# A change to a kernel

A Trainium2 kernel in raw Bass. Each change is traced through the code before it is run; then its result is given, and at the end why.

## The inputs

From the reference program:

~~~python
D_MODEL = 2048
BATCH = 1
SEQ = 256
DEPTH = 1
CHUNK = 64
EPS = 1e-6
ATTN_WIDTH = D_MODEL // 2
HEAD_DIM = 64
N_Q_HEADS = ATTN_WIDTH // HEAD_DIM
N_KV_HEADS = max(1, N_Q_HEADS // 8)
Q_PER_KV = N_Q_HEADS // N_KV_HEADS
WINDOW = 128
WINDOW_CHUNKS = max(1, WINDOW // CHUNK)
KEY_BLOCK = WINDOW_CHUNKS * CHUNK
RET_WIDTH = D_MODEL - ATTN_WIDTH
RET_HEAD_DIM = 256
N_RET_HEADS = RET_WIDTH // RET_HEAD_DIM
D_FF = 4 * D_MODEL
KV_WIDTH = N_KV_HEADS * HEAD_DIM
IN_COLS = ATTN_WIDTH + 2 * KV_WIDTH + 4 * RET_WIDTH
N_MOD = 6
kernel_name = "hybrid_swa_sink_retention_block"
_drawn_inputs = setup_inputs
def setup_inputs(seed: int = 0) -> dict:
    key = jax.random.key(seed)
    ks = jax.random.split(key, 16)
    f32 = jnp.float32
    nrm = lambda k, shape, s: jax.random.normal(k, shape, f32) * s
    return {
        "x": nrm(ks[0], (BATCH, SEQ, D_MODEL), 1.0),
        "c": nrm(ks[1], (BATCH, D_MODEL), 1.0),
        "w_ada": nrm(ks[2], (DEPTH, D_MODEL, N_MOD * D_MODEL), 0.5 * D_MODEL ** -0.5),
        "b_ada": nrm(ks[3], (DEPTH, N_MOD * D_MODEL), 0.01),
        "g_mix": 1.0 + nrm(ks[4], (DEPTH, D_MODEL), 0.02),
        "w_in": nrm(ks[5], (DEPTH, D_MODEL, IN_COLS), D_MODEL ** -0.5),
        "beta_attn": 1.0 + nrm(ks[6], (DEPTH, ATTN_WIDTH), 0.02),
        "sinks": nrm(ks[7], (DEPTH, N_Q_HEADS), 1.0),
        "g_ret": 1.0 + nrm(ks[8], (DEPTH, RET_WIDTH), 0.02),
        "w_out": nrm(ks[9], (DEPTH, D_MODEL, D_MODEL), D_MODEL ** -0.5),
        "g_ffn": 1.0 + nrm(ks[10], (DEPTH, D_MODEL), 0.02),
        "w1": nrm(ks[11], (DEPTH, D_MODEL, D_FF), D_MODEL ** -0.5),
        "w2": nrm(ks[12], (DEPTH, D_FF, D_MODEL), D_FF ** -0.5),
        "g_final": 1.0 + nrm(ks[13], (D_MODEL,), 0.02),
    }
def setup_inputs(seed=0):
    import zlib
    import numpy as np
    out = dict(_drawn_inputs(seed))
    spreads = {}
    factors = {'b_ada': 2.878,
     'g_mix': 5.408,
     'beta_attn': 25.723,
     'sinks': 8.0,
     'g_ret': 38.336,
     'g_ffn': 18.901,
     'g_final': 7.88}
    for name, (base, spread) in spreads.items():
        noise = np.random.default_rng([zlib.crc32(name.encode()), seed]).standard_normal(out[name].shape)
        drawn = base * np.exp(spread * noise) if base else spread * noise
        out[name] = __import__('jax').numpy.asarray(drawn.astype(out[name].dtype))
    for name, factor in factors.items():
        out[name] = (out[name] * factor).astype(out[name].dtype)
    return out
~~~

## The kernel

This version passes the check below. Parts that the changes do not touch are left out, as marked.

~~~python
from contextlib import ExitStack
import numpy as np
import concourse.bass as bass
from concourse import mybir
F32 = mybir.dt.float32
F32R = mybir.dt.float32r
ACT = mybir.ActivationFunctionType
ALU = mybir.AluOpType
AX_X = mybir.AxisListType.X
P = 128
D = 2048
T = 256
TT = T // P
KT = D // P
# ... lines 15 to 17 left out
ATTN = D // 2
RET_HEAD = 256
RET_HEADS = (D - ATTN) // RET_HEAD
PAIRS = ATTN // P
FF = 4 * D
EPS = 1e-6
G = 2048
STAGES = 4
SLOTS = 6
FEAT_COLS = 256
TOK_COLS = 512
STRIPS = D // TOK_COLS
Q0 = 0
KV0 = ATTN
QR0 = ATTN + 2 * KV_COLS
# ... lines 33 to 39 stand in the diff
KV_JOB = ("feat", KV0)
Q_JOBS = [("wide", Q0 + TOK_COLS * n) for n in range(2)]
QK_JOBS = [("wide", QR0 + TOK_COLS * n) for n in range(4)]
GR_JOBS = [("tok", GR0 + TOK_COLS * n) for n in range(2)]
VR_JOBS = [("tok", VR0 + TOK_COLS * n) for n in range(2)]
def over(jobs, k0, nk):
    return [(kind, c0, k0, nk) for kind, c0 in jobs]
JOBS = over([KV_JOB] + Q_JOBS + QK_JOBS + GR_JOBS[:1] + VR_JOBS, *SEGMENTS[0])
J_A = len(JOBS)
JOBS += over([KV_JOB], *SEGMENTS[1]) + over(GR_JOBS[1:], 0, 10) + over(Q_JOBS + QK_JOBS + GR_JOBS[:1] + VR_JOBS[:1], *SEGMENTS[1])
J_B = len(JOBS)
JOBS += over([KV_JOB] + Q_JOBS, *SEGMENTS[2]) + over(VR_JOBS[1:], 4, 12) + over(QK_JOBS + GR_JOBS + VR_JOBS[:1], *SEGMENTS[2])
J_BQ, J_BGR = J_B + 1, J_B + 8
J_OA = len(JOBS)
JOBS += [("out_attn", TOK_COLS * n, 0, KT // 2) for n in range(STRIPS)]
J_OR = len(JOBS)
JOBS += [("out_ret", TOK_COLS * n, KT // 2, KT // 2) for n in range(STRIPS)]
J_MLP = len(JOBS)
PIECES = {4: (4,), 6: (3, 3), 8: (4, 4), 10: (3, 3, 2, 2), 12: (3, 3, 3, 3)}
def pieces(j):
    kind, _, k0, nk = JOBS[j]
    sizes = (nk,) if kind == "feat" else PIECES[nk]
    return [(k0 + sum(sizes[:q]), n) for q, n in enumerate(sizes)]
N_GROUPS = [len(pieces(j)) for j in range(J_MLP)]
FIRST = [sum(N_GROUPS[:j]) for j in range(J_MLP + 1)]
LAST_GROUP = [f - 1 for f in FIRST[1:]]
FIRST_PART = [j < J_OA and JOBS[j][2] == 0 for j in range(J_MLP)]
# ... lines 67 to 92 stand in the diff
    return P * (t + 1)
def build(nc, x, c, w_ada, b_ada, g_mix, w_in, beta_attn, sinks, g_ret, w_out, g_ffn, w1, w2,
          g_final, consts, decay_in, out):
    with ExitStack() as ctx:
# ... lines 97 to 102 left out
        def sb(name, shape, dt, offset):
            return nc.alloc_sbuf_tensor_at(name, shape, dt, offset=offset)
        def sem(name):
            return ctx.enter_context(nc.semaphore(name))
        x_sb = sb("x_sb", [P, TT, D], F32, region(16))
        act_hl = sb("act_hl", [P, KT, 2 * T], F32R, region(32))
        y_at = region(32)
        xn_T = sb("xn_T", [P, KT, T], F32, y_at)
        xn2 = sb("xn2", [P, TT, D], F32, y_at + 16384)
# ... lines 112 to 117 stand in the diff
        stage = sb("stage", [P, SLOTS, G], F32, stage_at)
        gate_rows = sb("gate_rows", [P, 2, D], F32, stage_at + STAGES * G * 4)
        w_hi = sb("w_hi", [P, 2, G], F32R, region(16))
        w_lo = sb("w_lo", [P, 2, G], F32R, region(16))
        acc = sb("acc", [P, 2, D], F32, region(16))
        r_at = region(16)
        q_T = sb("q_T", [P, PAIRS, T], F32, r_at)
        v_ret = sb("v_ret", [P, 2, TT, TOK_COLS], F32, r_at + 8192)
        f_acc = sb("f_acc", [P, TT, D], F32, r_at)
        k_dup = sb("k_dup", [P, 2, T], F32, region(2))
        v_att = sb("v_att", [P, TT, KV_COLS], F32, region(1))
        p_at = region(6)
        tmp_at = region(3)
        probs = [sb("probs_even", [P, 768], F32, p_at), sb("probs_odd", [P, 768], F32, tmp_at)]
        probs_T = sb("probs_T", [P, 768], F32, p_at + 3072)
        diag = sb("diag", [P, TT, P], F32, p_at)
        decay = sb("decay", [P, RET_HEADS, 384], F32, p_at)
        tmp = sb("tmp", [P, 2, T], F32, tmp_at)
        vec_rows = sb("vec_rows", [64, P], F32, tmp_at)
        cst = sb("cst", [P, P + 384], F32, region(2))
        ident, dist = cst[:, 0:P], cst[:, P:P + 384]
        ones = sb("ones", [P, P], F32, region(0.5))
        small = sb("small", [P, 348], F32, region(348 / 256))
        assert place["at"] <= 229368
        vec_T = small[:, 0:64]
        scale1, shift1, scale2, shift2 = (small[:, 64 + 16 * n:80 + 16 * n] for n in range(4))
# ... lines 144 to 163 left out
        ps = ctx.enter_context(nc.psum_tensor("ps", [P, 4, 512], F32))
        vec_loaded, x_loaded, cst_loaded, sinks_loaded = map(sem, ("vec_loaded", "x_loaded", "cst_loaded", "sinks_loaded"))
        decay_loaded, gfin_loaded, out_stored = map(sem, ("decay_loaded", "gfin_loaded", "out_stored"))
        bias_loaded = [sem(f"bias_loaded{n}") for n in range(2)]
        stage_full = [sem(f"stage_full{n}") for n in range(SLOTS)]
        gate_rows_full = [sem(f"gate_rows_full{n}") for n in range(2)]
        hi_ready = sem("hi_ready")
        lo_ready = sem("lo_ready")
        group_used = sem("group_used")
        evacuated = sem("evacuated")
        cross_copied = sem("cross_copied")
        acc_zeroed, gate_rows_used, ones_set, inv_ready = map(
            sem, ("acc_zeroed", "gate_rows_used", "ones_set", "inv_ready"))
        vec_turned, vec_ready, mod_summed, mod_ready = map(sem, ("vec_turned", "vec_ready", "mod_summed", "mod_ready"))
        squares, normed, turned, turned_out = map(sem, ("squares", "normed", "turned", "turned_out"))
        h_ready, mod_hi, act_ready = map(sem, ("h_ready", "mod_hi", "act_ready"))
        kv_spread, kv_ready, scaled_keys = map(sem, ("kv_spread", "kv_ready", "scaled_keys"))
        scores_done, logits_ready, exp_done, probs_ready = map(sem, ("scores_done", "logits_ready", "exp_done", "probs_ready"))
        probs_turned, probs_T_ready, pv_done, att_hi, att_ready = map(
            sem, ("probs_turned", "probs_T_ready", "pv_done", "att_hi", "att_ready"))
        qk_done, qk_decayed, gate_silu, ret_done, ret_normed = map(
            sem, ("qk_done", "qk_decayed", "gate_silu", "ret_done", "ret_normed"))
        ret_turned, ret_hi, ret_ready = map(sem, ("ret_turned", "ret_hi", "ret_ready"))
        gate_spread, gate_copied, x_updated, hid_f32, hid_hi, hid_ready, act_out = map(
            sem, ("gate_spread", "gate_copied", "x_updated", "hid_f32", "hid_hi", "hid_ready", "act_out"))
        vec_step = sem("vec_step")
        out_ready = sem("out_ready")
# ... lines 191 to 196 stand in the diff
        w_in_v = w_in[0].rearrange("(k p) n -> p k n", p=P)
        w_out_v = w_out[0].rearrange("(k p) n -> p k n", p=P)
        w1_v = w1[0].rearrange("(k p) n -> p k n", p=P)
        w2_v = w2[0].rearrange("(k p) n -> p k n", p=P)
        x_v = x[0].rearrange("(t p) n -> p t n", p=P)
        out_v = out[0].rearrange("(t p) n -> p t n", p=P)
        def group_source(j, q):
            kind, c0, _, _ = JOBS[j]
            k, n = pieces(j)[q]
            w = w_out_v if j >= J_OA else w_in_v
            return w[:, k:k + n, c0:c0 + (FEAT_COLS if kind == "feat" else TOK_COLS)]
        def group_width(g):
            j = max(j for j in range(J_MLP) if FIRST[j] <= g)
            return pieces(j)[g - FIRST[j]][1] * (FEAT_COLS if JOBS[j][0] == "feat" else TOK_COLS)
        def tile_width(n):
            return 2 * SEGMENTS[n // KT][1] * P if n < 3 * KT else D
# ... lines 213 to 223 left out
        def result_of(j):
            kind, c0, _, _ = JOBS[j]
            if c0 == KV0:
                return k_dup[:, :, :]
            if c0 < KV0:
                return q_T[:, c0 // P:c0 // P + 4, :]
            if kind == "wide":
                return qk_ret[:, (c0 - QR0) // P:(c0 - QR0) // P + 4, :]
            if c0 < GR0:
                return v_ret[:, (c0 - VR0) // TOK_COLS, :, :]
            return gate[:, (c0 - GR0) // TOK_COLS, :, :]
        def pair_at(g, step):
            b, odd = divmod(g - step - FIRST[J_BQ] - 1, 2)
            return b if not odd and 0 <= b < PAIRS else None
        block = ctx.enter_context(nc.Block())
        @block.sync
        def _(sp):
            def load_group(src, slot, read):
                if not isinstance(read, int) or read > 0:
                    sp.wait_ge(lo_ready, read)
                dst = stage[:, slot, 0:src.shape[1] * src.shape[2]].rearrange("p (k n) -> p k n", k=src.shape[1])
                sp.dma_start(dst, src).then_inc(stage_full[slot], 16)
            sources = [group_source(j, q) for j in range(J_MLP) for q in range(N_GROUPS[j])]
            for i, (what, n) in enumerate(ITEMS):
# ... lines 248 to 255 stand in the diff
                load_group(src, i % SLOTS, i - SLOTS + 1)
                if (what, n) == ("group", G_OA + 3):
                    sp.wait_ge(pv_done, PAIRS)
                    sp.dma_start(decay[:, :, :], decay_in.rearrange("h p n -> p h n")).then_inc(decay_loaded, 16)
            def w1_groups(row, g0):
                for u in range(4):
                    src = w1_v[:, 8 * (u % 2):8 * (u % 2) + 8, bass.ds(row + FEAT_COLS * (u // 2), FEAT_COLS)]
# ... lines 263 to 267 left out
            def w2_block(s, g0, with_ada):
                def job(n, n_static):
                    if with_ada:
                        sp.wait_ge(gate_rows_used, s * 4 + (3 + n_static))
                        rows = w_ada_v[:, bass.ds(s * 4 + (4 + n_static), 1), GT2:GT2 + D].rearrange("p a n -> p (a n)")
                        sp.dma_start(gate_rows[:, n_static % 2, :], rows).then_inc(gate_rows_full[n_static % 2], 16)
                    for q in range(T_GROUPS):
                        src = w2_v[:, bass.ds(s * KT + 4 * q, 4), bass.ds(n * TOK_COLS, TOK_COLS)]
                        g = g0 + n * T_GROUPS + q
                        load_group(src, q % STAGES, PRE + g - STAGES + 1)
                if with_ada:
                    for n in range(STRIPS):
                        job(n, n)
                else:
                    with sp.Fori(0, STRIPS) as n:
                        job(n, None)
            def load_gate_rows(m):
                if m >= 2:
                    sp.wait_ge(gate_rows_used, m - 1)
                else:
                    sp.wait_ge(lo_ready, len(ITEMS))
                sp.dma_start(gate_rows[:, m % 2, :], w_ada[0, m * P:(m + 1) * P, GT2:GT2 + D]).then_inc(gate_rows_full[m % 2], 16)
# ... lines 290 to 310 left out
        def _(pool):
            zeroed, biased = 0, [0, 0]
            def load_bias(dst, col, a):
                pool.dma_start(dst, b_ada[0:1, col:col + dst.shape[1]]).then_inc(bias_loaded[a], 16)
# ... lines 315 to 320 left out
            def start_segment(s):
                a, (k0, nk) = ACC_OF[s], SEGMENTS[s]
# ... lines 323 to 328 left out
            def start_sum(u):
                col, a = MOD_UNITS[u]
                if col == GT2:
                    pool.wait_ge(gate_spread, STRIPS)
                else:
                    pool.wait_ge(mod_summed, u + 2)
                zero(a)
# ... lines 336 to 343 stand in the diff
            pool.wait_ge(act_ready, len(CHUNKS) + KT // 2)
            nc.gpsimd.memset(f_acc[:, :, :], 0.0).then_inc(f_zeroed, 1)
        @block.scalar
        def _(act):
            act.dma_start(vec_rows[V_MIX:V_MIX + KT, :], g_mix.rearrange("a (k p) -> (a k) p", p=P)).then_inc(vec_loaded, 16)
            act.dma_start(vec_rows[V_FFN:V_FFN + KT, :], g_ffn.rearrange("a (k p) -> (a k) p", p=P)).then_inc(vec_loaded, 16)
            act.dma_start(vec_rows[V_BETA:V_BETA + 8, :], beta_attn.rearrange("a (k p) -> (a k) p", p=P)).then_inc(vec_loaded, 16)
            act.dma_start(vec_rows[V_GRET:V_GRET + 8, :], g_ret.rearrange("a (k p) -> (a k) p", p=P)).then_inc(vec_loaded, 16)
            act.dma_start(vec_rows[V_C:V_C + KT, :], c.rearrange("a (k p) -> (a k) p", p=P)).then_inc(vec_loaded, 16)
            act.dma_start(cst[:, :], consts).then_inc(cst_loaded, 16)
            act.dma_start(x_sb[:, :, :], x_v).then_inc(x_loaded, 16)
            act.dma_start(sink_row, sinks.to_broadcast([P, 16])).then_inc(sinks_loaded, 16)
# ... lines 356 to 363 left out
            for r in range(8):
                act.wait_ge(turned, r + 1)
                nc.scalar.activation(xn_T[:, 2 * r:2 * r + 2, :], ps[:, r % 4, :].rearrange("p (k n) -> p k n", k=2),
                                     ACT.Copy).then_inc(turned_out, 1)
            def round_group(g, slot, ring, i_fill, width=G):
                act.wait_ge(stage_full[slot], 16 * i_fill)
                if not isinstance(g, int) or g >= 2:
                    act.wait_ge(group_used, g - 1)
                nc.scalar.activation(w_hi[:, ring, 0:width], stage[:, slot, 0:width], ACT.Copy).then_inc(hi_ready, 1)
            def static_group(g):
# ... lines 374 to 376 left out
                item = ITEM_OF_GROUP[g]
                round_group(g, item % SLOTS, g % 2, item // SLOTS + 1, group_width(g))
            def modulate(s):
                act.wait_ge(mod_ready, s + 1)
# ... lines 381 to 384 left out
            def modulated_head(s):
                for k, n in CHUNKS[CHUNKS_BEFORE[s]:CHUNKS_BEFORE[s + 1]]:
# ... lines 387 to 392 left out
            def copy_gate(n, spread):
# ... lines 394 to 396 left out
                nc.scalar.activation(tmp.rearrange("p a n -> p (a n)"), ps[:, n % 2, :], ACT.Copy).then_inc(gate_copied, 1)
# ... lines 398 to 408 left out
            def keep_part(j):
                act.wait_ge(group_used, FIRST[j + 1])
                if j and not FIRST_PART[j - 1]:
                    act.wait_ge(evacuated, j)
                if JOBS[j][1:2] == GR_JOBS[0][1:]:
                    act.wait_ge(act_ready, CHUNKS_BEFORE[1])
                if JOBS[j][1:2] == GR_JOBS[1][1:]:
                    act.wait_ge(act_ready, CHUNKS_BEFORE[2])
                nc.scalar.activation(result_of(j), psum_of(j), ACT.Copy).then_inc(evacuated, 1)
            def keep_attn_part(j):
                c0 = JOBS[j][1]
                act.wait_ge(group_used, FIRST[j + 1])
                act.wait_ge(evacuated, j)
                act.wait_ge(qk_done, RET_HEADS)
                nc.scalar.activation(y_part[:, :, c0:c0 + TOK_COLS], psum_of(j), ACT.Copy).then_inc(evacuated, 1)
# ... lines 424 to 440 left out
            def copy_probs_T(b):
# ... lines 442 to 444 left out
                nc.scalar.activation(probs_T[:, 256:768], ps[:, 2, :], ACT.Copy).then_inc(probs_T_ready, 1)
                nc.scalar.activation(probs_T[:, 0:256], ps[:, 3, 0:256], ACT.Copy).then_inc(probs_T_ready, 1)
            def attention_head(b):
                act.wait_ge(pv_done, b + 1)
                if b == 0:
                    act.wait_ge(group_used, G_B)
                nc.scalar.activation(act_hl[:, b, 0:T], ps[:, 3, 256:512], ACT.Copy, scale=vec_T[:, V_BETA + b:V_BETA + b + 1]).then_inc(att_hi, 1)
            def retention_head(h):
# ... lines 453 to 455 left out
                for e in range(2):
                    k = 2 * h + e
                    nc.scalar.activation(act_hl[:, PAIRS + k, 0:T], ps[:, h, e * T:(e + 1) * T], ACT.Copy,
                                         scale=vec_T[:, V_GRET + k:V_GRET + k + 1]).then_inc(ret_hi, 1)
# ... lines 460 to 498 left out
            act.wait_ge(mod_ready, 5)
# ... lines 500 to 502 left out
            for k in range(KT):
                if k % 2 == 0:
                    act.wait_ge(turned, 8 + k // 2 + 1)
                nc.scalar.activation(h2_T[:, k, :], ps[:, (k // 2) % 4, (k % 2) * T:(k % 2 + 1) * T], ACT.Identity,
                                     bias=shift2[:, k:k + 1], scale=scale2[:, k:k + 1]).then_inc(h_ready, 1)
            def fills(g0, u):
                return FILLS[u % STAGES] + (g0 - G_MLP + u) // STAGES + 1
            def hidden_cross(n, used, pair):
                if isinstance(n, int) and n == 0:
                    act.wait_ge(x_updated, TT * STRIPS)
# ... lines 513 to 568 left out
            act.wait_ge(gained, STRIPS - 1)
# ... lines 570 to 575 left out
        def _(pe):
            pe.wait_ge(vec_loaded, 80)
            pe.wait_ge(cst_loaded, 16)
            nc.tensor.transpose(ps[:, 0, 0:64], vec_rows[:, :], ident[0:64, 0:64]).then_inc(vec_turned, 1)
# ... lines 580 to 593 left out
            def turn_second(r):
                pe.wait_ge(x_normed, r // 2 + 1)
                if r >= 4:
                    pe.wait_ge(h_ready, KT + 2 * (r - 4) + 2)
# ... lines 598 to 602 left out
            def sum_mod(a, bank, col, chunks=KT):
                for k in range(chunks):
                    last = nc.tensor.matmul(ps[:, bank, col + k:col + k + 1], acc[:, a, k * P:(k + 1) * P], ones[:, 0:1], start=True, stop=True)
                last.then_inc(mod_summed, 1)
            pe.wait_ge(ones_set, 1)
            pe.wait_ge(turned_out, 8)
            pe.wait_ge(lo_ready, ITEM_OF_TILE[KT - 1] + 1)
            sum_mod(ACC_OF[0], 0, 0, 2 * SEGMENTS[0][1])
# ... lines 611 to 619 left out
            def feature_tile(kt, ring, pair):
# ... lines 621 to 623 left out
                for e in range(2):
                    ws = slice(kt % 8 * FEAT_COLS + e * P, kt % 8 * FEAT_COLS + (e + 1) * P)
                    last = nc.tensor.matmul(ps_job[:, 2 * pair + e, T:2 * T], w_lo[:, ring, ws], act_hl[:, kt, 0:T], start=False,
                                            stop=(kt == KT - 1))
                return last
            def wide_group(k0, n, ring, pair, first_group, last_group):
                for k in range(n):
                    a_hi, a_lo = act_hl[:, k0 + k, 0:T], act_hl[:, k0 + k, T:2 * T]
                    for e in range(4):
                        o = ps_job[:, 2 * pair + e // 2, e % 2 * T:(e % 2 + 1) * T]
                        ws = slice(k * TOK_COLS + e * P, k * TOK_COLS + (e + 1) * P)
# ... lines 635 to 643 left out
            def token_group(src, k0, ring, pair, first_group, last_group, rows_first=False, n=4):
                steps = [(k, t) for t in range(TT) for k in range(n)] if rows_first else [(k, t) for k in range(n) for t in range(TT)]
                for k, t in steps:
# ... lines 647 to 649 left out
                        wh = w_hi[:, ring, k * TOK_COLS:(k + 1) * TOK_COLS]
                        wl = w_lo[:, ring, k * TOK_COLS:(k + 1) * TOK_COLS]
# ... lines 652 to 657 left out
            def spread_kv():
                pe.wait_ge(evacuated, J_B + 1)
                for e in range(2):
                    for half in range(2):
                        last = nc.tensor.matmul(ps[half * 64:half * 64 + 64, 0, e * T:(e + 1) * T], ident[:, e * 64:e * 64 + 64],
                                                tmp[:, 0, :], start=True, stop=True, skip_group_check=True)
                last.then_inc(kv_spread, 1)
                for t in range(TT):
                    last = nc.tensor.transpose(ps[:, 1, t * P:(t + 1) * P], tmp[:, 1, t * P:(t + 1) * P], ident)
                last.then_inc(kv_spread, 1)
            def scores(b):
# ... lines 669 to 677 stand in the diff
                for t in range(TT):
                    nk = key_count(t)
                    for e in range(2):
                        last = nc.tensor.matmul(ps[:, e, P * t:P * t + nk], q_T[64 * e:64 * e + 64, b, t * P:(t + 1) * P],
                                                k_dup[64 * e:64 * e + 64, b // 4, 0:nk], start=True, stop=True)
                last.then_inc(scores_done, 1)
            def turn_probs(b):
# ... lines 685 to 690 stand in the diff
                        nc.tensor.transpose(ps[:, 2, e * 256 + m * P:e * 256 + (m + 1) * P], probs[b % 2][:, s], ident)
                for e in range(2):
                    last = nc.tensor.transpose(ps[:, 3, e * P:(e + 1) * P], probs[b % 2][:, e * P:(e + 1) * P], ident)
                last.then_inc(probs_turned, 1)
            def probs_values(b):
                pe.wait_ge(probs_T_ready, 2 * b + 2)
                kv = slice(64 * (b // 4), 64 * (b // 4) + 64)
                for e in range(2):
                    o = ps[64 * e:64 * e + 64, 3, 256:512]
                    nc.tensor.matmul(o[:, 0:P], v_att[:, 0, kv], probs_T[:, e * P:(e + 1) * P], start=True, stop=True)
                    for m in range(2):
# ... lines 702 to 707 stand in the diff
                        o = ps[:, h, 0:T] if m == 0 else ps[:, h, T:T + P]
                        last = nc.tensor.matmul(o, qk_ret[:, PAIRS + 2 * h + e, m * P:(m + 1) * P],
                                                qk_ret[:, 2 * h + e, m * P:T], start=(e == 0), stop=(e == 1))
                last.then_inc(qk_done, 1)
            def ret_values(h):
                v0, v1 = (v_ret[:, h // 2, t, (h % 2) * RET_HEAD:(h % 2 + 1) * RET_HEAD] for t in range(TT))
                nc.tensor.matmul(ps[:, h, 0:256], decay[:, h, 0:P], v0, start=True, stop=True)
                nc.tensor.matmul(ps[:, h, 256:512], decay[:, h, P:2 * P], v0, start=True, stop=False)
                nc.tensor.matmul(ps[:, h, 256:512], decay[:, h, 2 * P:3 * P], v1, start=False, stop=True).then_inc(ret_done, 1)
            def turn_ret(h):
                pe.wait_ge(ret_normed, h + 1)
                for e in range(2):
                    for t in range(TT):
                        last = nc.tensor.transpose(ps[:, h, e * T + t * P:e * T + (t + 1) * P],
                                                   gate[:, h // 2, t, (2 * (h % 2) + e) * P:(2 * (h % 2) + e + 1) * P], ident)
                last.then_inc(ret_turned, 1)
            def spread_gate(n, bank):
                nc.tensor.matmul(ps[:, bank, :], ones[:, :], acc[:, 1, n * 512:(n + 1) * 512], start=True, stop=True).then_inc(gate_spread, 1)
            for j in range(J_MLP):
                kind = JOBS[j][0]
                for q in range(N_GROUPS[j]):
                    g = FIRST[j] + q
                    k0, nk = pieces(j)[q]
                    pe.wait_ge(lo_ready, ITEM_OF_GROUP[g] + 1)
                    if q == 0 and jobs_out_before(j):
                        pe.wait_ge(evacuated, jobs_out_before(j))
                    if g in SEG_START:
                        pe.wait_ge(act_ready, CHUNKS_BEFORE[SEG_START.index(g) + 1])
                    if g == G_OA:
                        pe.wait_ge(att_ready, PAIRS // 2)
                    if g == G_OA + 1:
                        pe.wait_ge(att_ready, PAIRS)
# ... lines 740 to 743 left out
                    elif kind == "wide":
# ... lines 745 to 747 left out
                    if g in SUM_AFTER:
                        seg = SUM_AFTER.index(g)
                        pe.wait_ge(lo_ready, ITEM_OF_TILE[(seg + 1) * KT - 1] + 1)
                        sum_mod(ACC_OF[seg], 4 - 2 * seg, 0, 2 * SEGMENTS[seg][1])
                    if g == G_B + 1:
# ... lines 753 to 764 stand in the diff
                        pe.wait_ge(qk_decayed, RET_HEADS)
                        pe.wait_ge(evacuated, J_OA)
                        for h in range(RET_HEADS):
                            ret_values(h)
                    if g in (G_OA + 4, G_OA + 5):
                        turn_ret(2 * (g - G_OA - 4))
                        turn_ret(2 * (g - G_OA - 4) + 1)
                    if j >= J_OR - 1 and j < J_MLP - 1 and q == 1:
# ... lines 773 to 784 stand in the diff
                turn_second(r)
            for r in range(8):
                if r % 4 == 0:
                    pe.wait_ge(lo_ready, PRE + 1 + G_MLP + r // 4)
                if r == 0:
                    pe.wait_ge(evacuated, J_MLP - 1)
                pe.wait_ge(act_ready, len(CHUNKS) + r + 1)
# ... lines 792 to 797 left out
            def w1_job(g, j, jj):
                for q in range(2):
                    u = 2 * jj + q
                    pe.wait_ge(lo_ready, PRE + 1 + u + g)
# ... lines 802 to 808 left out
            def w2_block(g0, j0, blocks_done, last):
                for jj in range(STRIPS):
                    for q in range(T_GROUPS):
                        pe.wait_ge(lo_ready, PRE + 1 + 4 * jj + q + g0)
# ... lines 813 to 818 left out
                        token_group(hid_hl, 4 * q, q % 2, (PB + jj) % 2, q == 0, q == T_GROUPS - 1,
                                    last and jj == STRIPS - 1 and q == T_GROUPS - 1)
                        if last and q == 0:
                            if jj == 0:
                                pe.wait_ge(gate_rows_used, KT)
                            if jj >= 2:
                                pe.wait_ge(gate_copied, STRIPS + jj - 1)
# ... lines 826 to 833 left out
        def _(dve):
# ... lines 835 to 839 left out
            dve.wait_ge(vec_turned, 1)
            nc.vector.tensor_copy(vec_T, ps[:, 0, 0:64]).then_inc(vec_ready, 1)
            dve.wait_ge(vec_ready, 1)
            def sum_tile(n):
# ... lines 844 to 854 stand in the diff
                link(nc.vector.reciprocal(rstd, std))
                return refine(rstd, mean_sq, newton[:, 0:2])
            def refine(r, v, step):
                link(nc.vector.tensor_tensor(step, r, r, ALU.mult))
                link(nc.vector.scalar_tensor_tensor(out=step, in0=step, scalar=-0.5, in1=v, op0=ALU.mult, op1=ALU.mult))
                return nc.vector.scalar_tensor_tensor(out=r, in0=step, scalar=1.5, in1=r, op0=ALU.add, op1=ALU.mult)
            def make_diag():
                for t in range(TT):
                    last = nc.vector.tensor_scalar(diag[:, t, :], ident, rstd[:, t:t + 1], None, ALU.mult)
                    if t == 0:
                        link(last)
# ... lines 866 to 872 stand in the diff
                    make_diag()
                if n == 12:
                    dve.wait_ge(sinks_loaded, 16)
                    s4 = sink4.rearrange("p (b t e) -> p b t e", b=PAIRS, t=2)
                    n4 = nsink4.rearrange("p (b t e) -> p b t e", b=PAIRS, t=2)
# ... lines 878 to 880 left out
            def take_modulation(s):
                (k, nk), bank = SEGMENTS[s], (0, 2, 0)[s]
                dve.wait_ge(mod_summed, s + 1)
                link(nc.vector.tensor_copy(shift1[:, k:k + nk], ps[:, bank, 0:nk]))
                nc.vector.scalar_tensor_tensor(out=scale1[:, k:k + nk], in0=ps[:, bank, nk:2 * nk], scalar=1.0, in1=vec_T[:, V_MIX + k:V_MIX + k + nk],
                                               op0=ALU.add, op1=ALU.mult).then_inc(mod_ready, 1)
                dve.wait_ge(mod_ready, s + 1)
            def split_group(g, slot, ring, n_hi, width=G):
# ... lines 889 to 891 left out
                nc.vector.tensor_tensor(w_lo[:, ring, 0:width], stage[:, slot, 0:width], w_hi[:, ring, 0:width].bitcast(F32), ALU.subtract).then_inc(lo_ready, 1)
            split_group(0, ITEM_OF_GROUP[0] % SLOTS, 0, 1, group_width(0))
            take_modulation(0)
            dve.wait_ge(turned_out, 8)
            for k in range(SEGMENTS[0][1]):
                nc.vector.tensor_scalar(xn_T[:, k, :], xn_T[:, k, :], scale1[:, k:k + 1], shift1[:, k:k + 1],
                                        ALU.mult, ALU.add).then_inc(h_ready, 1)
            def modulated_tail(s):
                for i in range(CHUNKS_BEFORE[s], CHUNKS_BEFORE[s + 1]):
                    k, n = CHUNKS[i]
                    dve.wait_ge(mod_hi, i + 1)
                    nc.vector.tensor_tensor(act_hl[:, k:k + n, T:2 * T], xn_T[:, k:k + n, :], act_hl[:, k:k + n, 0:T].bitcast(F32),
                                            ALU.subtract).then_inc(act_ready, 1)
            modulated_tail(0)
            def sum_cross(dst, pair, crossed):
                dve.wait_ge(cross_copied, crossed)
# ... lines 908 to 916 stand in the diff
                        h = 2 * b + e
                        slope = 2.0 ** (-8.0 * (h + 1) / (2 * PAIRS))
                        last = nc.vector.scalar_tensor_tensor(out=probs[b % 2][:, at + e * nk:at + (e + 1) * nk], in0=dist[:, P * t:P * t + nk],
                                                              scalar=float(np.float32(slope)), in1=ps[:, e, P * t:P * t + nk],
                                                              op0=ALU.mult, op1=ALU.add)
# ... lines 922 to 933 left out
                nc.vector.tensor_tensor(d_sink, sink4[:, 4 * b:4 * b + 4], nmax, ALU.add).then_inc(logits_ready, 1)
            def invert_sums(b):
                dve.wait_ge(exp_done, 5 * b + 5)
                link(nc.vector.tensor_tensor(p_den, p_sum, p_sink, ALU.add))
                nc.vector.reciprocal(p_inv, p_den).then_inc(inv_ready, 1)
            def attention_tail(b):
                dve.wait_ge(att_hi, b + 1)
                nc.vector.scalar_tensor_tensor(out=act_hl[:, b, T:2 * T], in0=ps[:, 3, 256:512], scalar=vec_T[:, V_BETA + b:V_BETA + b + 1],
                                               in1=act_hl[:, b, 0:T].bitcast(F32), op0=ALU.mult, op1=ALU.subtract).then_inc(att_ready, 1)
            def group_stats():
                for h in range(RET_HEADS):
                    dve.wait_ge(ret_done, h + 1)
                    for t in range(TT):
                        i = 2 * h + t
                        steps[0] += 1
                        nc.vector.bn_stats(bn6[:, 6 * i:6 * i + 6], ps[:, h, t * 256:(t + 1) * 256]).then_inc(vec_step, 1)
# ... lines 950 to 954 left out
                nc.vector.tensor_scalar(gn_var, bn2.rearrange("p (i m) -> p i m", m=2)[:, :, 1], EPS, None, ALU.add).then_inc(var_ready, 1)
            def group_norm(h):
# ... lines 957 to 961 left out
                for t in range(TT):
# ... lines 963 to 965 left out
                    nc.vector.scalar_tensor_tensor(out=s, in0=ps[:, h, t * 256:(t + 1) * 256], scalar=bn2[:, 2 * i:2 * i + 1],
# ... lines 967 to 976 left out
            def retention_tail(h):
                dve.wait_ge(ret_hi, 2 * h + 2)
                for e in range(2):
                    k = 2 * h + e
                    nc.vector.scalar_tensor_tensor(out=act_hl[:, PAIRS + k, T:2 * T], in0=ps[:, h, e * T:(e + 1) * T],
                                                   scalar=vec_T[:, V_GRET + k:V_GRET + k + 1], in1=act_hl[:, PAIRS + k, 0:T].bitcast(F32),
                                                   op0=ALU.mult, op1=ALU.subtract).then_inc(ret_ready, 1)
            def gated_strip(part, n, spread):
# ... lines 985 to 993 left out
                link(nc.vector.tensor_tensor(x_sb[:, :, s], x_sb[:, :, s], part[:, :, s], ALU.add))
            def add_residual(part, n, j, pair, used, rows=None):
                s = slice(n * 512, (n + 1) * 512)
                gate_n = tmp.rearrange("p a n -> p (a n)")
                if rows is None:
                    dve.wait_ge(group_used, used)
                else:
                    dve.wait_ge(first_rows_done, rows)
                steps[0] += 1
                nc.vector.tensor_tensor(part[:, 0, s], ps_job[:, 2 * pair, :], gate_n, ALU.mult).then_inc(vec_step, 1)
                if rows is not None:
                    dve.wait_ge(vec_step, steps[0])
                    nc.vector.tensor_tensor(x_sb[:, 0, s], x_sb[:, 0, s], part[:, 0, s], ALU.add).then_inc(x_updated, 1)
                    dve.wait_ge(group_used, used)
                nc.vector.tensor_tensor(part[:, 1, s], ps_job[:, 2 * pair + 1, :], gate_n, ALU.mult).then_inc(evacuated, 1)
                if rows is None:
                    dve.wait_ge(vec_step, steps[0])
                    nc.vector.tensor_tensor(x_sb[:, 0, s], x_sb[:, 0, s], part[:, 0, s], ALU.add).then_inc(x_updated, 1)
                dve.wait_ge(evacuated, j + 1)
                nc.vector.tensor_tensor(x_sb[:, 1, s], x_sb[:, 1, s], part[:, 1, s], ALU.add).then_inc(x_updated, 1)
            def add_projected(n, j, pair):
                s = slice(n * 512, (n + 1) * 512)
                gate_n = tmp.rearrange("p a n -> p (a n)")
                dve.wait_ge(group_used, FIRST[j + 1])
                if n == 0:
                    dve.wait_ge(evacuated, J_OR)
                nc.vector.tensor_tensor(y_part[:, :, s], y_part[:, :, s], ps_job[:, 2 * pair:2 * pair + 2, :], ALU.add).then_inc(evacuated, 1)
# ... lines 1021 to 1028 left out
                nc.vector.tensor_tensor(x_sb[:, :, s], x_sb[:, :, s], y_part[:, :, s], ALU.add).then_inc(x_updated, TT)
            def take_out(j):
                kind, c0, k0, nk = JOBS[j]
                pair = j % 2
                if j == J_MLP - 1:
                    add_residual(y_part, STRIPS - 1, j, pair, FIRST[j + 1], 1)
# ... lines 1035 to 1038 left out
                dve.wait_ge(group_used, FIRST[j + 1])
                if FIRST_PART[j - 1]:
                    dve.wait_ge(evacuated, j)
                dst = tmp[:, :, :] if j == J_B else result_of(j)
                nc.vector.tensor_tensor(dst, psum_of(j), result_of(j), ALU.add).then_inc(evacuated, 1)
            for j in range(J_MLP):
# ... lines 1045 to 1052 stand in the diff
                        attention_tail(pair_at(g, 8))
                    if g - 2 in LAST_GROUP[J_A:J_OA] and not FIRST_PART[LAST_GROUP.index(g - 2)]:
                        take_out(LAST_GROUP.index(g - 2))
                    if g - 1 in LAST_GROUP[J_OR:]:
                        take_out(LAST_GROUP.index(g - 1))
# ... lines 1058 to 1061 left out
                    if pair_at(g, 4) is not None:
                        invert_sums(pair_at(g, 4))
                    if g == G_B + 3:
                        dve.wait_ge(kv_spread, 2)
                        nc.vector.tensor_copy(v_att[:, :, :], ps[:, 1, 0:256].rearrange("p (t n) -> p t n", t=2)).then_inc(kv_ready, 1)
                    if pair_at(g, 3) is not None:
                        logits(pair_at(g, 3))
                    if g == G_OA + 2:
                        dve.wait_ge(decay_loaded, 16)
                        for h in range(RET_HEADS):
                            dve.wait_ge(qk_done, h + 1)
                            nc.vector.tensor_tensor(decay[:, h, :], ps[:, h, 0:384], decay[:, h, :], ALU.mult).then_inc(qk_decayed, 1)
                    if g == G_OA + 3:
                        group_stats()
                    if g in (G_OA + 4, G_OA + 5):
                        group_norm(2 * (g - G_OA - 4))
                        group_norm(2 * (g - G_OA - 4) + 1)
                    if g in (G_OA + 6, G_OA + 7):
                        retention_tail(2 * (g - G_OA - 6))
# ... lines 1081 to 1086 stand in the diff
            split_group(G_MLP, 0, 0, G_MLP + 1)
            take_out(J_MLP - 1)
            dve.wait_ge(squares, 2 + 2 * STRIPS)
            link(nc.vector.tensor_reduce(bn2[:, 0:2], sq_sum.rearrange("p (t n) -> p t n", t=TT), AX_X, ALU.add))
# ... lines 1091 to 1099 left out
            def split_hidden(r):
                ks = slice(2 * r, 2 * r + 2)
                dve.wait_ge(h_ready, KT + 2 * r + 2)
                nc.vector.tensor_copy(act_hl[:, ks, 0:T], h2_T[:, ks, :]).then_inc(mod_hi, 1)
                dve.wait_ge(mod_hi, len(CHUNKS) + r + 1)
                nc.vector.tensor_tensor(act_hl[:, ks, T:2 * T], h2_T[:, ks, :], act_hl[:, ks, 0:T].bitcast(F32),
                                        ALU.subtract).then_inc(act_ready, 1)
# ... lines 1107 to 1124 left out
            def add_strip(jj, used, pair):
                s = slice(jj * 512, (jj + 1) * 512)
                dve.wait_ge(group_used, used)
                dve.wait_ge(f_zeroed, 1)
                nc.vector.tensor_tensor(f_acc[:, :, s], f_acc[:, :, s], ps_job[:, 2 * pair:2 * pair + 2, :], ALU.add).then_inc(evacuated, 1)
            def sum_gate_rows(slot, k, fill, summed):
                dve.wait_ge(gate_rows_full[slot], 16 * fill)
                if isinstance(summed, int) and summed == 0:
                    dve.wait_ge(bias_loaded[1], 96)
                else:
                    dve.wait_ge(gate_rows_used, summed)
                nc.vector.scalar_tensor_tensor(out=acc[:, 1, :], in0=gate_rows[:, slot, :], scalar=vec_T[:, bass.ds(V_C + k, 1)],
                                               in1=acc[:, 1, :], op0=ALU.mult, op1=ALU.add).then_inc(gate_rows_used, 1)
            def w1_two(n0, g0, j0, m, first=False):
                for jj in range(2):
                    for q in range(2):
# ... lines 1141 to 1153 left out
            def w1_first(n0, g0, j0, after_w2):
                for u in range(4):
                    if u >= 2 or after_w2:
                        split_group(g0 + u, u % STAGES, u % 2, g0 + u + 1)
                    if u == 0 and after_w2:
                        add_strip(STRIPS - 1, g0, (PB + 1) % 2)
# ... lines 1160 to 1165 left out
            def apply_gain(n):
                cols = slice(n * 512, (n + 1) * 512)
                dve.wait_ge(gfin_loaded, 16)
                dve.wait_ge(x_updated, TT * (STRIPS + n + 1))
# ... lines 1170 to 1175 left out
            def w2_block(g0, j0, n_last, last, s=None):
                for jj in range(STRIPS):
                    for q in range(T_GROUPS):
# ... lines 1179 to 1184 left out
                        if jj == 0 and q == 1:
                            hidden_tail(n_last, KT - 2)
# ... lines 1187 to 1193 left out
                        if last and q == 3:
                            gated_strip(f_acc, jj, STRIPS + jj + 1)
# ... lines 1196 to 1205 left out
            dve.wait_ge(squares, 2 + 4 * STRIPS)
# ... lines 1207 to 1209 left out
            dve.wait_ge(gained, STRIPS - 1)
# ... lines 1211 to 1246 left out
~~~

## The check

Each version is built for the chip and then run in the instruction-level simulator with its race detector on. The run must end, and the outputs must be finite and agree with the reference within bounds. A version can fail by a data race, a semaphore race, a deadlock, NaN or inf, wrong values, a read of memory that it has not written, or a refusal by the build. The simulator fills memory that was never written with NaN and refuses most reads of bytes that still belong to an earlier tile. The race detector takes semaphore waits and drains, with what follows from them, as order. Queue order serves between TensorE's matmuls and transposes, except in the row-tile case below; on another engine it does not order a compute instruction's write after an earlier compute instruction's read, whatever the distance. It also counts as data races, when nothing orders them, two engines on one PSUM bank and 32-partition quadrant, reads included; two matmuls from different row tiles of one tiling mode into one bank and quadrant; and two Pool instructions in which different Q7 cores both read or both write the same 16 partitions, the cores being counted from each operand's start partition. A wait on an engine's compute instruction covers its earlier compute instructions. Most reads of SBUF or PSUM bytes last written under another tensor's name are refused, padding included.

## Change 1, to the kernel above

~~~diff
--- before.py
+++ after.py
@@ -33,7 +33,6 @@
 KR0 = QR0 + D - ATTN
 VR0 = KR0 + D - ATTN
 GR0 = VR0 + D - ATTN
-HALF = KT // 2
 SEGMENTS = [(0, 4), (4, 6), (10, 6)]
 CHUNKS = [(0, 2), (2, 2), (4, 3), (7, 3), (10, 3), (13, 3)]
 CHUNKS_BEFORE = [sum(k < k0 for k, _ in CHUNKS) for k0, _ in SEGMENTS] + [len(CHUNKS)]
@@ -67,26 +66,31 @@
 G_A, G_B, G_OA = FIRST[J_A], FIRST[J_B], FIRST[J_OA]
 SEG_START = [0, G_A, G_B]
 SUM_AFTER = [None, G_A - 4, G_B - 5]
-SH2_PAIR = 5
 SUPER = FF // D
 G_MLP = FIRST[J_MLP]
 F_JOBS = D // FEAT_COLS
 T_GROUPS = 4
 SH1, SC1, GT1, SH2, SC2, GT2 = (n * D for n in range(6))
-MOD_UNITS = [(SH2, 0), (GT1, 1), (SC2, 0), (GT2, 1)]
-ACC_OF = (1, 0, 1, 0, 1, 0)
-BIASES = (32, 32, 64, 48, 80, 64)
+MOD_UNITS = [(SC2, 0), (GT1, 1), (GT2, 1)]
+ACC_OF = (1, 0, 1, 0, 1)
+BIASES = (32, 32, 64, 48, 80)
+SC2_TILE, GT1_TILE = 3 * KT, 4 * KT
 PRE = 6 * KT
+def values_group(b):
+    return FIRST[J_BQ] + 7 + 2 * b
 def tiles_before(g):
-    middle = max(0, (g - G_B + 5) * 5 // 4)
-    return KT + min(KT, (16 * g + 6) // 7) + min(KT, max(0, g - G_A + 1)) + min(3 * KT, middle)
+    middle = max(0, (g - G_B + 4) * 6 // 7)
+    return KT + min(KT, (16 * g + 6) // 7) + min(KT, max(0, g - G_A + 1)) + min(2 * KT, middle)
 ITEMS = [("tile", n) for n in range(KT)]
 for _g in range(FIRST[J_MLP]):
     while sum(i[0] == "tile" for i in ITEMS) < tiles_before(_g):
         ITEMS.append(("tile", sum(i[0] == "tile" for i in ITEMS)))
+    if _g - 2 in [values_group(b) for b in range(PAIRS)]:
+        ITEMS += [("row", _g - 2 - values_group(0)), ("row", _g - 1 - values_group(0))]
     ITEMS.append(("group", _g))
 ITEM_OF_GROUP = [i for i, item in enumerate(ITEMS) if item[0] == "group"]
 ITEM_OF_TILE = [i for i, item in enumerate(ITEMS) if item[0] == "tile"]
+ITEM_OF_ROW = [i for i, item in enumerate(ITEMS) if item[0] == "row"]
 FILLS = [sum(i % SLOTS == slot for i in range(len(ITEMS))) for slot in range(SLOTS)]
 V_MIX, V_FFN, V_BETA, V_GRET, V_C = 0, 16, 32, 40, 48
 def key_count(t):
@@ -112,6 +116,7 @@
         gate = sb("gate", [P, 2, TT, TOK_COLS], F32, y_at)
         qk_ret = sb("qk_ret", [P, 2 * PAIRS, T], F32, y_at + 16384)
         y_part = sb("y_part", [P, TT, D], F32, y_at + 16384)
+        rows = sb("rows", [P, TOK_COLS], F32, y_at + 8192)
         h2_T = sb("h2_T", [P, KT, T], F32, y_at)
         hid_hl = sb("hid_hl", [P, KT, 2 * T], F32R, y_at)
         stage_at = region(48)
@@ -191,6 +196,7 @@
         f_zeroed = sem("f_zeroed")
         var_ready, std_ready = map(sem, ("var_ready", "std_ready"))
         x_normed = sem("x_normed")
+        rows_loaded, rows_summed = map(sem, ("rows_loaded", "rows_summed"))
         first_rows_done = sem("first_rows_done")
         gained = sem("gained")
         w_ada_v = w_ada[0].rearrange("(k p) n -> p k n", p=P)
@@ -248,8 +254,8 @@
                 if what == "tile" and n < 3 * KT:
                     k, (k0, nk) = n % KT, SEGMENTS[n // KT]
                     src = w_ada[0, k * P:(k + 1) * P, :].rearrange("p (v n) -> p v n", v=6)[:, 0:2, k0 * P:(k0 + nk) * P]
-                elif what == "tile":
-                    k, c0 = n % KT, MOD_UNITS[n // KT - 3][0]
+                elif what == "tile" or what == "row":
+                    k, c0 = n % KT, MOD_UNITS[n // KT - 3][0] if what == "tile" else SH2
                     src = w_ada[0, k * P:(k + 1) * P, c0:c0 + D].rearrange("p (a n) -> p a n", a=1)
                 else:
                     src = sources[n]
@@ -336,8 +342,13 @@
                 load_bias(acc[0:1, a, :], col, a)
             pool.wait_ge(mod_summed, 1)
             start_segment(2)
-            for u in range(len(MOD_UNITS)):
-                start_sum(u)
+            start_sum(0)
+            pool.wait_ge(act_ready, len(CHUNKS))
+            for n in range(STRIPS):
+                pool.dma_start(rows[32 * n:32 * n + 32, :], b_ada[0:1, SH2 + TOK_COLS * n:SH2 + TOK_COLS * (n + 1)].to_broadcast([32, TOK_COLS])
+                               ).then_inc(rows_loaded, 16)
+            start_sum(1)
+            start_sum(2)
             pool.wait_ge(mod_ready, 5)
             pool.dma_start(acc[:, 0, :], g_final.rearrange("(a n) -> a n", a=1).to_broadcast([P, D])).then_inc(gfin_loaded, 16)
             pool.wait_ge(squares, 2 + 2 * STRIPS)
@@ -669,9 +680,6 @@
                 pe.wait_ge(evacuated, J_BQ + b // 4 + 1)
                 if b:
                     pe.wait_ge(logits_ready, b)
-                if b == SH2_PAIR:
-                    pe.wait_ge(lo_ready, ITEM_OF_TILE[4 * KT - 1] + 1)
-                    sum_mod(0, 0, 384)
                 if b == 0:
                     pe.wait_ge(scaled_keys, 1)
                     pe.wait_ge(kv_ready, 1)
@@ -685,6 +693,7 @@
                 pe.wait_ge(probs_ready, b + 1)
                 if b:
                     pe.wait_ge(att_ready, b)
+                    pe.wait_ge(lo_ready, ITEM_OF_ROW[2 * b - 1] + 1)
                 for e in range(2):
                     for m in range(2):
                         s = slice(256 + e * 256 + m * P, 256 + e * 256 + (m + 1) * P)
@@ -702,6 +711,19 @@
                         s = slice(256 + e * 256 + m * P, 256 + e * 256 + (m + 1) * P)
                         last = nc.tensor.matmul(o[:, P:2 * P], v_att[:, m, kv], probs_T[:, s], start=(m == 0), stop=(m == 1))
                 last.then_inc(pv_done, 1)
+            def row_sums(b):
+                for k in (2 * b, 2 * b + 1):
+                    item = ITEM_OF_ROW[k]
+                    pe.wait_ge(stage_full[item % SLOTS], 16 * (item // SLOTS + 1))
+                    for n in range(STRIPS):
+                        last = nc.tensor.matmul(ps[32 * n:32 * n + 32, 2, :], vec_T[:, V_C + k:V_C + k + 1].to_broadcast([P, 32]),
+                                                stage[:, item % SLOTS, n * TOK_COLS:(n + 1) * TOK_COLS], start=(k == 2 * b), stop=(k > 2 * b))
+                last.then_inc(rows_summed, 1)
+            def turn_rows():
+                for m in range(4):
+                    o = ps[:, 2, 0:KT].rearrange("p (n m) -> p n m", m=4)[:, :, m]
+                    last = nc.tensor.matmul(o, rows[:, m * P:(m + 1) * P], ident.rearrange("p (n c) -> p n c", c=32)[:, :, 0], start=True, stop=True)
+                last.then_inc(mod_summed, 1)
             def ret_qk(h):
                 for m in range(2):
                     for e in range(2):
@@ -753,12 +775,14 @@
                         spread_kv()
                     if pair_at(g, 6) is not None:
                         probs_values(pair_at(g, 6))
+                        row_sums(pair_at(g, 6))
                     if pair_at(g, 5) is not None:
                         turn_probs(pair_at(g, 5))
                     if pair_at(g, 1) is not None:
                         scores(pair_at(g, 1))
                     if g == G_OA:
                         pe.wait_ge(att_ready, PAIRS)
+                        pe.wait_ge(lo_ready, ITEM_OF_ROW[KT - 1] + 1)
                         for h in range(RET_HEADS):
                             ret_qk(h)
                     if g == G_OA + 1:
@@ -773,12 +797,12 @@
                         n = j + 1 - J_OR
                         if n == 0:
                             pe.wait_ge(ret_ready, 2 * RET_HEADS)
-                            pe.wait_ge(lo_ready, ITEM_OF_TILE[5 * KT - 1] + 1)
+                            pe.wait_ge(lo_ready, ITEM_OF_TILE[GT1_TILE + KT - 1] + 1)
                         if n >= 2:
                             pe.wait_ge(gate_copied, n - 1)
                         spread_gate(n, n % 2)
                     if g == G_MLP - 3:
-                        pe.wait_ge(lo_ready, ITEM_OF_TILE[6 * KT - 1] + 1)
+                        turn_rows()
                         sum_mod(0, 3, 0)
             PB = J_MLP % 2
             for r in range(4):
@@ -844,11 +868,16 @@
                 a, k, item, cols = ACC_OF[n // KT], n % KT, ITEM_OF_TILE[n], tile_width(n)
                 dve.wait_ge(stage_full[item % SLOTS], 16 * (item // SLOTS + 1))
                 if k:
-                    dve.wait_ge(lo_ready, ITEM_OF_TILE[n - 1] + 1)
+                    dve.wait_ge(lo_ready, item)
                 else:
                     dve.wait_ge(bias_loaded[a], BIASES[n // KT])
                 nc.vector.scalar_tensor_tensor(out=acc[:, a, 0:cols], in0=stage[:, item % SLOTS, 0:cols], scalar=vec_T[:, V_C + k:V_C + k + 1],
                                                in1=acc[:, a, 0:cols], op0=ALU.mult, op1=ALU.add).then_inc(lo_ready, 1)
+            def add_rows(b):
+                dve.wait_ge(rows_summed, b + 1)
+                if b == 0:
+                    dve.wait_ge(rows_loaded, 64)
+                nc.vector.tensor_tensor(rows[:, :], rows[:, :], ps[:, 2, :], ALU.add).then_inc(lo_ready, 2)
             def row_norm(total, roots):
                 nc.vector.tensor_scalar(mean_sq, total, 1.0 / D, EPS, ALU.mult, ALU.add).then_inc(var_ready, 1)
                 dve.wait_ge(std_ready, roots)
@@ -866,7 +895,7 @@
                 last.then_inc(normed, 1)
             for n in range(KT):
                 sum_tile(n)
-                if n == 9:
+                if n == 7:
                     dve.wait_ge(squares, 2)
                     link(row_norm(sq_sum[:, 0:2], 1))
                     dve.wait_ge(vec_ready, 1)
@@ -908,9 +937,6 @@
                 nc.vector.tensor_tensor(dst, ps_job[:, 2 * pair:2 * pair + 2, 0:T], tmp[:, :, :], ALU.add).then_inc(evacuated, 1)
             def logits(b):
                 dve.wait_ge(scores_done, b + 1)
-                if b == SH2_PAIR:
-                    dve.wait_ge(mod_summed, 4)
-                    nc.vector.tensor_copy(shift2, ps[:, 0, 384:384 + KT]).then_inc(mod_ready, 1)
                 for t in range(TT):
                     nk, at = key_count(t), 256 * t
                     for e in range(2):
@@ -1045,8 +1071,10 @@
                 for q in range(N_GROUPS[j]):
                     g = FIRST[j] + q
                     for i in range(ITEM_OF_GROUP[g - 1] + 1 if g else 0, ITEM_OF_GROUP[g]):
-                        if g:
+                        if g and ITEMS[i][0] == "tile":
                             sum_tile(ITEMS[i][1])
+                        elif g and ITEMS[i][1] % 2:
+                            add_rows(ITEMS[i][1] // 2)
                     if g:
                         split_group(g, ITEM_OF_GROUP[g] % SLOTS, g % 2, g + 1, group_width(g))
                     if pair_at(g, 8) is not None:
@@ -1081,6 +1109,7 @@
                         retention_tail(2 * (g - G_OA - 6) + 1)
                     if j == J_MLP - 1 and q == 1:
                         dve.wait_ge(mod_summed, 5)
+                        nc.vector.tensor_copy(shift2, ps[:, 2, 0:KT]).then_inc(mod_ready, 1)
                         nc.vector.scalar_tensor_tensor(out=scale2, in0=ps[:, 3, 0:KT], scalar=1.0, in1=vec_T[:, V_FFN:V_FFN + KT],
                                                        op0=ALU.add, op1=ALU.mult).then_inc(mod_ready, 1)
                         gated_strip(y_part, STRIPS - 1, STRIPS)
~~~

### Trace

1. The hunks, in order.
 - `HALF` and `SH2_PAIR` go.
 - `MOD_UNITS`, `ACC_OF`, `BIASES` and `tiles_before` change. Items `("row", k)` and `ITEM_OF_ROW` are new.
 - `rows` [128, 512] F32 sits at `y_at + 8192`; `rows_loaded` and `rows_summed` are new.
 - Sync loads rows of the SH2 columns into `stage`.
 - Pool loads the SH2 bias into `rows` between `start_sum(0)` and `start_sum(1)`.
 - PE drops the SH2 sum in `scores`. It gains `row_sums` (bank 2), `turn_rows` (bank 2), and waits in `turn_probs` and at `G_OA`. The `spread_gate` wait becomes `ITEM_OF_TILE[GT1_TILE + KT - 1] + 1`, and the wait before the last `sum_mod` goes.
 - DVE: `sum_tile` waits `lo_ready, item`; `add_rows` is new; the `row_norm` place moves from 9 to 7; the `shift2` copy moves to the end.

2. Constants. Tiles number 16+16+16+32 = 80 and rows 16, so `PRE = 6 * KT` = 96 still equals the non-group items. Bias counts on acc1 are 32, 64, 80 and on acc0 32, 48, matching `BIASES` through `ACC_OF`; the 96 for GT2 still holds. `mod_summed` reaches 5 from three segments, `turn_rows` and `sum_mod`. `mod_ready` reaches 5 from three, `shift2` and `scale2`. All counts agree.

3. `rows` occupies bytes 8192 to 10240 from `y_at`. `gate` takes 2·2·512·4 = 8192 bytes and ends there; `qk_ret` and `y_part` start at 16384. `xn_T` k = 8 lies underneath. Can the bias DMA overwrite live `xn_T`? `pool.wait_ge(act_ready, len(CHUNKS))` waits for all six chunks, whose DVE subtraction follows the ACT rounding through `mod_hi`. `h2_T` later reuses the bytes after `act.wait_ge(mod_ready, 5)`, which follows PE's `turn_rows`. All 128 partitions of `rows` are filled by four DMAs of 32 and awaited at 64. This closes.

4. Group positions. Segment 2 of `JOBS` from `J_B`: KV 1 group, two Q jobs 4, the (4, 12) value job 4, seven jobs of two groups 14, total 23. So `G_OA = G_B + 23`. The eight output jobs have nk = 8, two groups each, so `G_MLP = G_B + 39`. `FIRST[J_BQ] = G_B + 1`.

5. Rows against bank 2. `values_group(b) = G_B + 8 + 2b` equals the group where `pair_at(g, 6)` gives b. For b = 0, PE does `probs_values(0)` after `probs_T_ready` 2, so ACT has finished bank 2, and then `row_sums(0)` writes it. The four outputs lie in partitions 0, 32, 64, 96, one quadrant each. All contract over 128 rows, so there are no different row tiles, and each quadrant has its own `first_mm` clearing, as the Trainium skill's PSUM page states. `add_rows(0)` waits `rows_summed` 1 and raises `lo_ready` by 2 for both rows. `turn_probs(1)` waits `ITEM_OF_ROW[1] + 1` before writing bank 2. This closes as a race.

6. Can that last wait hang? `turn_probs(1)` runs at group G_B+9. Row items 0 and 1 precede group G_B+10. The older wait `att_ready, 1` already needs `attention_tail(0)`, which DVE issues at `pair_at(g, 8)`, g = G_B+10, after that group's split. `add_rows(0)` comes earlier in the same DVE trip, so the new wait asks for less. For b = 7 the rows precede group G_OA+1, and PE at `G_OA` already needs `attention_tail(7)` from that trip. Row loads at item i need `lo_ready` i−5, which DVE reaches without PE passing `row_sums`. Slot reuse follows `lo_ready` after `rows_summed`. This closes.

7. `turn_rows`: column 4n+m of bank 2 receives `rows[32n, 128m + p]`, which is SH2 element 512n+128m+p, chunk 4n+m. The layout is right.

8. The slower tile schedule. Only `middle = (g - G_B + 4) * 6 // 7` brings in SC2 and GT1, and the other terms are saturated at 48 by then (G_B − G_A = 21). SC2 (tiles 48 to 63) completes when 6x//7 ≥ 16, x = 19, g = G_B+15. GT1 (tiles 64 to 79) completes when 6x//7 ≥ 32: x = 37 gives 222//7 = 31, x = 38 gives 228//7 = 32. So tile 79 stands just before group g = G_B+34.

9. Is GT1 ready when PE wants it? `if j >= J_OR - 1 and j < J_MLP - 1 and q == 1` first holds at j = J_OR−1, q = 1, which is group G_OA+7 = G_B+30. There n = 0 and PE executes `pe.wait_ge(lo_ready, ITEM_OF_TILE[GT1_TILE + KT - 1] + 1)`, index 79. PE has used groups through G_B+30 and cannot take G_B+31 until tile 79 is summed.

10. Can DVE reach tile 79 meanwhile? Its trip g handles only the items between groups g−1 and g, so tile 79 comes after `split_group(G_B + 33)`. That split subtracts `w_hi` for that group, produced by `round_group`, which waits `act.wait_ge(group_used, g - 1)`: for G_B+33 this is G_B+32 uses, through group G_B+31. `group_used` is one per group, as `keep_part` waiting `FIRST[j + 1]` shows. PE stands after G_B+30, so the count stops at G_B+31, one short.

11. The cycle: PE waits for tile 79 from DVE, DVE waits for ACT's rounding of G_B+33, ACT waits for PE's group G_B+31. Could tile 79 be taken early anywhere? The `j` loop is the only caller of `sum_tile` after the first 16 tiles. The former schedule, (g−G_B+5)·5//4, reached tile 79 at x = 26, g = G_B+21, nine groups before the wait; that margin is gone.

12. Other places: the dropped wait before `sum_mod(0, 3, 0)` is covered by group G_B+36's own `lo_ready` wait. `lo_ready, item` in `sum_tile` asks only for earlier items of the same DVE stream.

13. Weighing: banks, aliases and counts close, while the wait at G_B+30 for work placed before G_B+34 holds on every schedule, with a weight ring only two deep. The forecast is a deadlock before any output is written.

Verdict before the run: it deadlocks (chance of passing: 4 in 100).

### Result

The version deadlocked.

~~~text
DeadlockException: Deadlock detected!
simulate(): machine quiescent with 11 timeline(s) still parked — deadlock:
  Core 0: DVE waits for ACT, ACT waits for PE, PE waits for DVE.
  The program has branches, so an instruction said to be still to come may never run.
  Core 0: DVE is stuck at I-6451 (EventSemaphore, just before kernel.py:921): hi_ready (Sem117) is 64 and must be >= 65. ACT I-1254 (Activation, kernel.py:383) would add 1, but comes 2 instructions after I-1251, where ACT is stuck; 53 more instructions would add to it.
  Core 0: ACT is stuck at I-1251 (Activation, kernel.py:408): gate_spread (Sem157) is 0 and must be >= 1. PE I-4068 (Matmult, kernel.py:747) would add 1, but PE is stuck at it; 7 more instructions would add to it.
  Core 0: PE is stuck at I-4068 (Matmult, kernel.py:747): lo_ready (Sem118) is 159 and must be >= 161. DVE I-6452 (TensorTensor, kernel.py:921) would add 1, but comes 1 instruction after I-6451, where DVE is stuck; 58 more instructions would add to it.
  Core 0: SP is stuck at I-409 (DMACopy, kernel.py:251): lo_ready (Sem118) is 159 and must be >= 160. DVE I-6452 (TensorTensor, kernel.py:921) would add 1, but comes 1 instruction after I-6451, where DVE is stuck; 58 more instructions would add to it.
  Core 0: PL is stuck at I-796 (Memset, kernel.py:324): gate_spread (Sem157) is 0 and must be >= 4. PE
~~~

## Trying a fix

Steps 8 to 11 found it. PE's 161 is tile 79 (item 160), placed before group 65. DVE's 65 is `split_group` 64. ACT's `gate_spread` wait stands before that rounding. `middle` must place GT1 before group 62, `G_B + 31`; the SH2 row path stays unchanged.

~~~diff
--- before.py
+++ after.py
@@ -80,5 +80,5 @@
     return FIRST[J_BQ] + 7 + 2 * b
 def tiles_before(g):
-    middle = max(0, (g - G_B + 4) * 6 // 7)
+    middle = max(0, (g - G_B + 5) * 8 // 9)
     return KT + min(KT, (16 * g + 6) // 7) + min(KT, max(0, g - G_A + 1)) + min(2 * KT, middle)
 ITEMS = [("tile", n) for n in range(KT)]
~~~

At group `G_B + 31`, 36 * 8 // 9 = 32, so tile 79 is summed before any split beyond the group PE has used. There is still at most one tile per group, and the totals of 80 tiles and 16 rows stay. SC2 starts one group earlier, still later than in the old schedule, and the SC2 and GT1 biases are ready well before. The risk is a fault in the new row path after this wait, such as `turn_rows`, that the deadlock hid. Chance of passing: 85 in 100.

The patched version passed the check.

The pass confirms that placing tile 79 before group 62 ends the deadlock, with the SH2 row path kept; the patched version was not run on a chip. The patch cures the fault and gives up only part of the slower tile pacing. "There is still at most one tile per group" is true of `middle` alone: early on, `(16 * g + 6) // 7` adds two or three. That `middle` must place GT1 before group 62 is too strict: `hi_ready` at 64 shows that DVE had passed `split_group` 63 while PE stood at this wait, so tile 79 before group 64 would also meet it. That SC2 starts later than in the old schedule is false: there it followed SH2 and GT1 and started before `G_B + 22`, and with the patch it starts before `G_B - 3`. The first tile of `middle` comes later, before `G_B - 3` against `G_B - 4`.

## Why change 1 failed

The deciding rule is that a wait cannot be met when the producer's work for it stands behind the waiter's own later work; it comes from the code and the message. The original kernel had the same wait on tile 79, and `(g - G_B + 5) * 5 // 4`, which placed it before G_B+21, protected it. A chip (not run) would hang too: the Trainium skill's page on debugging hangs lists unsatisfiable semaphore waits as a cause.

The trace in hindsight. The forecast was right. Steps 8 to 10 decided it: tile 79 before G_B+34, PE's wait at G_B+30, DVE at `split_group(G_B + 33)`. Step 11 is false in one edge: "ACT waits for PE's group G_B+31". The message has ACT waiting for `gate_spread` ≥ 1, two instructions before the rounding. The `group_used` bound that step 10 counted (63 needed, 62 given) is sound from the printed lines but stands behind that wait, whose code is partly left out. The first run did not get far enough to judge all of steps 5 to 7 on the row sums; the patched version keeps them and passed. Step 3 is incomplete where it puts only `xn_T` k = 8 under `rows`: at 1024 bytes per k, bytes 8192 to 10240 hold k = 8 and 9, and the wait on all six chunks covers both.

To carry over. When a change slows or reorders a load schedule, recompute the group before which each awaited tile falls, and compare it with the group at which the consumer waits, given that the producer can run only a few groups ahead of it.
